# A change to a kernel

A Trainium2 kernel in Tile. Each change is traced through the code before it is run; then its result is given, and at the end why.

## The inputs

From the reference program:

~~~python
D_MODEL = 1024
BATCH = 1
SEQ = 256
DEPTH = 1
HEAD_DIM = 64
MIX_WIDTH = D_MODEL
FOX_WIDTH = MIX_WIDTH // 2
SB_WIDTH = MIX_WIDTH - FOX_WIDTH
N_FOX_HEADS = FOX_WIDTH // HEAD_DIM
N_SB_HEADS = SB_WIDTH // HEAD_DIM
IN_PROJ_WIDTH = 3 * FOX_WIDTH + 3 * SB_WIDTH + N_FOX_HEADS
Q_BLOCK = 128
N_MEM = 256
N_XATTN_HEADS = 4
XATTN_HEAD_DIM = D_MODEL // N_XATTN_HEADS
N_GROUPS = 4
EXPERTS_PER_GROUP = 4
N_EXPERTS = N_GROUPS * EXPERTS_PER_GROUP
TOP_K_IN_GROUP = 2
D_FF_EXPERT = D_MODEL // 4
EPS = 1e-6
DEPTH_2 = 2
GRID_W = 64
CTX_LEN = 256
GROUP_W = D_MODEL // N_GROUPS
A_HEADS = GROUP_W // HEAD_DIM
A_KV_HEADS = A_HEADS // 2
A_WINDOW = 128
BLK = 128
CONV_CH = GROUP_W
CONV_K = 31
C_HEADS = GROUP_W // HEAD_DIM
C_QK_DIM = HEAD_DIM // 2
C_V_DIM = HEAD_DIM
D_HEADS = GROUP_W // HEAD_DIM
NA_KH = 8
NA_KW = 16
FFN_HIDDEN = -(-8 * D_MODEL // (3 * 256)) * 256
IN_WIDTH = sum(PROJ_SIZES)
SPLIT_IDX = tuple(int(v) for v in np.cumsum(PROJ_SIZES)[:-1])
def setup_inputs(seed=0):
    out = dict(first_inputs(seed))
    for name, value in second_inputs(seed + 1).items():
        if name != "x":
            out[name + "_2"] = value
    return out
def setup_inputs(seed=0):
    import zlib
    import numpy as np
    out = dict(_drawn_inputs(seed))
    spreads = {}
    factors = {'norm_fox_out': 2.826,
     'norm_sb_out': 2.811,
     'norm_xattn': 8.0,
     'norm_mem': 8.0,
     'norm_ffn': 3.066,
     'b_router_group': 195.369,
     'b_router_expert': 6.523,
     'attn_sink_2': 34.484,
     'conv_b_2': 8.0,
     'conv_ln_g_2': 10.114,
     'conv_ln_b_2': 50.886,
     'diff_lq1_2': 8.0,
     'diff_lk1_2': 8.0,
     'diff_lq2_2': 7.302,
     'diff_lk2_2': 8.0,
     'diff_subln_g_2': 11.863,
     'na_rpb_2': 44.591,
     'norm_final': 7.928,
     'norm2_g_2': 3.949}
    for name, (base, spread) in spreads.items():
        noise = np.random.default_rng([zlib.crc32(name.encode()), seed]).standard_normal(out[name].shape)
        drawn = base * np.exp(spread * noise) if base else spread * noise
        out[name] = __import__('jax').numpy.asarray(drawn.astype(out[name].dtype))
    for name, factor in factors.items():
        out[name] = (out[name] * factor).astype(out[name].dtype)
    return out
~~~

## The kernel

This version passes the check below. Parts that the changes do not touch are left out, as marked.

~~~python
import math
import numpy as np
import concourse.bass as bass
import concourse.tile as tile
from concourse import mybir
F32 = mybir.dt.float32
F32R = mybir.dt.float32r
BF = mybir.dt.bfloat16
I32 = mybir.dt.int32
AF = mybir.ActivationFunctionType
ALU = mybir.AluOpType
AX = mybir.AxisListType
PS = bass.MemoryType.PSUM
P = 128
D = 1024
T = 256
KC = 8
NEG = -1e30
EPS = 1e-6
FF = 2816
# ... lines 21 to 26 stand in the diff
    i = np.arange(P)
    c = {}
    c["ident"] = (i[:, None] == i[None, :]).astype(np.float32)
# ... lines 30 to 52 left out
    dmask = np.tile(dm, (2, 4))
    def rope(dim):
# ... lines 55 to 64 left out
    cc, sc = rope(32)
    four = np.broadcast_to(np.array([4, 3, 2, 1], np.float32), (P, 4))
    slots = np.broadcast_to(np.arange(1, 65, dtype=np.float32), (P, 64))
    fold = (i[:, None] % 64 == np.arange(64)[None, :]).astype(np.float32)
    masks = np.concatenate([c["cmask"], c["lmask"], c["smask"], dmask], axis=1)
    adasel = (i[:, None] % 32 == np.arange(2)[None, :]).astype(np.float32)
    return np.concatenate([base, four, slots, fold, adasel, ca, sa, cc, sc, masks], axis=1)
NBASE = P * len(_CONST) + 134
NCONST = NBASE + 4 * T
# ... lines 74 to 84 left out
def _layout(inp):
# ... lines 86 to 92 left out
    def put(name, a):
        nonlocal off
        a = np.ascontiguousarray(a).reshape(P, -1)
        _SMALL[name] = (off, a.shape[1])
        off += a.shape[1]
        cols.append(a)
# ... lines 99 to 110 left out
    for l in range(2):
# ... lines 112 to 120 left out
        put(f"subln_{l}", np.tile(g["diff_subln_g_2"][l], 2))
# ... lines 122 to 130 left out
    gu = np.concatenate([g["w_exp_gate"][0], g["w_exp_up"][0]], axis=2).reshape(16, 2, 4, P, 512)
# ... lines 132 to 139 left out
    for l in range(2):
        out[f"w_ada_{l}"] = _pack(g["w_ada_2"][l], 256)
        out[f"w_in2_{l}"] = _pack(g["w_in_2"][l][:, pin], 256)
        out[f"w_out2_{l}"] = _pack(g["w_out_2"][l][pout], 256)
        out[f"w_g_{l}"] = _pack(g["w_gate_2"][l], 256)
        out[f"w_u_{l}"] = _pack(g["w_up_2"][l], 256)
# ... lines 146 to 152 stand in the diff
    def __init__(self, nc, tc, ins, out, small):
        self.nc, self.tc, self.ins, self.out, self.small_at = nc, tc, ins, out, small
        self.n_ev = 0
    cur = ""
    def mark(self, label):
        if label[:1] != "+":
            self.cur = label
        if self.marks is not None:
            self.marks.append((self.nc.next_id(), label))
    def sm(self, name, i=None, n=1):
        o, w = self.small_at[name]
        if i is None:
            return self.small[:, o:o + w]
        return self.small[:, o + i:o + i + n]
    def cst(self, name):
        i = _CONST.index(name)
        return self.const[:, i * P:(i + 1) * P]
    @staticmethod
    def kt(t, n=T):
        return t.rearrange("p (k n) -> p k n", n=n)
    def mm(self, ps, a, b, start, stop):
        self.nc.tensor.matmul(ps, a, b, start=start, stop=stop, skip_group_check=True)
    def bank(self, pool, name):
        return pool.tile([P, 512], F32, name=name)
    def act_pair(self, pool, n=KC, tag="x", w=T):
        return tuple(pool.tile([P, n, w], F32R, name=tag + s) for s in "hl")
    def evict(self, out, ps):
        self.n_ev += 1
        if self.n_ev % 2:
            self.nc.scalar.copy(out, ps)
        else:
            self.nc.vector.tensor_copy(out, ps)
    def split(self, hi, lo, src):
        self.nc.scalar.copy(hi, src)
        self.nc.vector.tensor_sub(lo, src, hi.bitcast(F32))
    def wtile(self, src, kc, cw):
        nc = self.nc
        w = []
        n = kc // 2 * cw
        for i in range(2):
            r = self.wraw.tile([P, 1024], F32, name="wraw")[:, :n]
            nc.sync.dma_start(r, src[:, i * n:i * n + n])
            hi = self.whi.tile([P, 1024], F32R, name="whi")
            lo = self.wlo.tile([P, 1024], F32R, name="wlo")
            nc.scalar.copy(hi[:, :n], r)
            nc.vector.tensor_sub(lo[:, :n], r, hi[:, :n].bitcast(F32))
            hv, lv = self.kt(hi[:, :n], cw), self.kt(lo[:, :n], cw)
            w += [(hv[:, k], lv[:, k]) for k in range(kc // 2)]
        return w
# ... lines 202 to 212 left out
        ps = self.bank(*(pool or (self.ps_mm, "mm")))
# ... lines 214 to 216 left out
        ps = self.bank(self.ps_mm, "mm")
# ... lines 218 to 222 left out
    def rstd(self, ps, inv):
        nc = self.nc
        a = self.st.tile([P, T], F32, name="rs_a")
        y = self.st.tile([P, T], F32, name="rs_y")
        u = self.st.tile([P, T], F32, name="rs_u")
        nc.scalar.activation(u, ps, AF.Ln, scale=inv, bias=self.eps)
        nc.scalar.activation(y, u, AF.Exp, scale=-0.5)
        nc.vector.tensor_scalar(a, ps, -0.5 * inv, -0.5 * EPS, op0=ALU.mult, op1=ALU.add)
        nc.vector.tensor_mul(u, a, y)
        nc.vector.tensor_mul(u, u, y)
        nc.vector.scalar_tensor_tensor(y, u, 1.5, y, op0=ALU.add, op1=ALU.mult)
        return y
    def sumsq(self, x, kc, lhs):
        nc = self.nc
        ps = self.bank(self.ps_t, "pt")[:, :T]
        for h in range(0, kc, 2):
            n = min(2, kc - h)
            sq = self.kt(self.sq.tile([P, 2 * T], F32, name="sq")[:, :n * T])
            nc.scalar.activation(sq, x[:, h:h + n], AF.Square)
            parts = [sq[:, i] for i in range(n)]
            if h + 2 < kc:
                red = self.sq.tile([P, T], F32, name="red")
                nc.vector.tensor_add(red, parts[0], parts[1])
                parts = [red]
            for i, p in enumerate(parts):
                self.mm(ps, lhs, p, h == 0 and i == 0, h + 2 >= kc and i == n - 1)
        return ps
    def norm(self, x, kc, gain, act, keep=None):
# ... lines 251 to 260 left out
    def norm_mod(self, x, gs, sh, act):
        nc = self.nc
        r = self.rstd(self.sumsq(x, KC, self.ones), 1.0 / D)
        for k in range(KC):
            y = self.yt.tile([P, T], F32, name="ym")
            hi, lo = act[0][:, k], act[1][:, k]
            nc.vector.scalar_tensor_tensor(y, x[:, k], gs(k), r, op0=ALU.mult, op1=ALU.mult)
            nc.scalar.activation(hi, y, AF.Identity, bias=sh(k))
            nc.vector.scalar_tensor_tensor(lo, y, sh(k), hi.bitcast(F32), op0=ALU.add, op1=ALU.subtract)
    def norm_out(self, x, gain):
        nc = self.nc
        r = self.rstd(self.sumsq(x, KC, self.ones), 1.0 / D)
        for k in range(KC):
            nc.vector.scalar_tensor_tensor(x[:, k], x[:, k], gain(k), r, op0=ALU.mult, op1=ALU.mult)
    def soft(self, ss, nk, sink=None, scale=1.0):
        nc = self.nc
        n = len(ss)
        nm = self.tiny.tile([P, 16], F32, name="nm")
        mx, sm, r, t = (nm[:, 4 * i:4 * i + n] for i in range(4))
        ps = []
# ... lines 281 to 298 left out
        ps = self.bank(self.ps_t, "pt")
        for j, b in enumerate(blocks):
            self.nc.tensor.transpose(ps[:, j * P:(j + 1) * P], b, self.cst("ident"))
# ... lines 302 to 315 left out
    def pv(self, po, qt, v, pT):
# ... lines 317 to 319 left out
    def run(self, stop=None):
        nc, tc = self.nc, self.tc
        from contextlib import ExitStack
        with ExitStack() as st:
# ... lines 324 to 332 left out
            self.ctx = k.tile([P, KC, T], F32, name="ctx")
            self.small = k.tile([P, self.ins["small"].shape[1]], F32, name="small")
            self.const = k.tile([P, NBASE], F32, name="const")
# ... lines 336 to 345 left out
            nc.vector.tensor_copy(self.constb[:, 0:P], self.cst("ident"))
            self.identb, self.cmask, self.lmask, self.smask = (self.constb[:, i * P:(i + 1) * P] for i in range(4))
            self.dmask = self.constb[:, 4 * P:]
            o = len(_CONST) * P
            self.four = self.const[:, o:o + 4]
            self.slots = self.const[:, o + 4:o + 68]
            self.fold = self.const[:, o + 68:o + 132]
            self.adasel = self.const[:, o + 132:o + 134]
# ... lines 354 to 387 stand in the diff
        for name, n in (("mm", 2), ("s", 3), ("t", 2), ("o", 1)):
            setattr(self, "ps_" + name, st.enter_context(self.tc.tile_pool(name=f"ps_{name}_{tag}", bufs=n, space=PS, **PSW)))
    def finish(self):
# ... lines 391 to 407 stand in the diff
        with tc.tile_pool(name="m1", bufs=1) as m:
            xn = self.act_pair(m)
            wf = self.kt(self.sm("w_f"), 8)
            pf = self.bank(self.ps_s, "s")
            def gates(h, y):
                for tt in range(2):
                    for k in range(2):
# ... lines 415 to 421 stand in the diff
            nc.scalar.activation(f[:, 1], f[:, 0], AF.Abs)
            nc.scalar.activation(f[:, 2], f[:, 1], AF.Exp, scale=-1.0)
            nc.scalar.activation(f[:, 1], f[:, 2], AF.Ln, bias=1.0)
            nc.vector.scalar_tensor_tensor(f[:, 3], f[:, 0], 0.0, f[:, 1], op0=ALU.min, op1=ALU.subtract)
            pc = self.bank(self.ps_t, "pt")
            self.mm(pc[0:8, 0:P], f[:, 3, 0:8], self.cst("tri"), True, True)
            self.mm(pc[0:8, P:2 * P], f[:, 3, 0:8], self.ones, False, False)
            self.mm(pc[0:8, P:2 * P], f[:, 3, 8:16], self.cst("tri"), False, True)
            ncT = m.tile([8, T], F32, name="ncT")
            nc.scalar.mul(ncT, pc[0:8, 0:T], -1.0)
            masks = self.wraw.tile([P, 1024], F32, name="wraw")
            nc.sync.dma_start(masks[:, 0:NMASK], self.ins["const"][:, NCONST:])
            nc.vector.tensor_copy(self.constb[:, P:], masks[:, 0:NMASK])
            oc = m.tile([P, KC, T], F32, name="oc")
            for side in range(2):
                self.mark("m1")
# ... lines 438 to 464 stand in the diff
        self.mark("fox")
        for c in range(2):
            po = self.bank(self.ps_o, "po")
            h = 4 * half + 2 * c
            for qt in range(2):
                nk = P * (qt + 1)
                ss = [self.bank(self.ps_s, "s")[:, :nk] for i in range(2)]
                for i, s in enumerate(ss):
                    bs = slice(64 * i, 64 * i + 64)
                    mm(s, q[bs, c, qt * P:qt * P + P], k[bs, c, :nk], True, False)
                for i, s in enumerate(ss):
                    mm(s, self.cst("ident")[0:8, h + i:h + i + 1].to_broadcast([8, P]), ncT[:, :nk], False, False)
                    mm(s[:, nk - P:nk], self.identb, self.cmask, False, True)
# ... lines 478 to 483 stand in the diff
        ntri = self.cst("ntri")
        self.mark("sb")
        for c in range(2):
            po = self.bank(self.ps_o, "po")
            pT = self.pt.tile([P, 2, 4, P], F32, name="pT").rearrange("p h n q -> p h (n q)")
            zs = [self.bank(self.ps_s, "s") for i in range(2)]
            for ks, qs, zc in ((0, 0, slice(0, T)), (P, P, slice(T, T + P))):
                for i, z in enumerate(zs):
                    bs = slice(64 * i, 64 * i + 64)
                    mm(z[:, zc], k[bs, c, ks:ks + P], q[bs, c, qs:T], ks == 0, False)
            for i, z in enumerate(zs):
# ... lines 495 to 500 left out
                nc.scalar.activation(a, a, AF.Ln, bias=1.0)
# ... lines 502 to 504 left out
                mm(z[:, T:384], ntri, sp[:, T:384], False, True)
                nc.scalar.activation(pT[:, i, 0:384], z[:, 0:384], AF.Exp)
            for j, w0, w1, o in ((0, 0, T, slice(0, T)), (1, T, 384, slice(P, T))):
# ... lines 508 to 518 stand in the diff
        self.mv = self.b1.tile([P, 2, D], F32, name="mv")
        for t in range(4):
            self.evict(self.mk[:, 2 * t:2 * t + 2], self.kt(self.fpair(self.wtile(self.ins["w_xkv"][t], KC, 256), mn)))
            yield
        for t in range(4):
            ps = self.tpair(self.wtile(self.ins["w_xkv"][4 + t], KC, 256), mn)
            self.evict(self.mv[:, :, t * T:(t + 1) * T], self.kt(ps))
            yield
    def xattn(self):
        nc, tc = self.nc, self.tc
        mm = self.mm
        self.mark("xa")
# ... lines 531 to 537 stand in the diff
            ox = self.act_pair(m)
            k, v = self.mk, self.mv
            self.mark("xatt")
            for h in range(4):
                pT = self.pt.tile([P, 2, 4, P], F32, name="pT").rearrange("p h n q -> p (h n q)")
                ss = [self.bank(self.ps_s, "s") for qt in range(2)]
                for qt, s in enumerate(ss):
                    for j in range(2):
                        mm(s[:, :T], q[:, 2 * h + j, qt * P:qt * P + P], k[:, 2 * h + j], j == 0, j == 1)
                ps, r = self.soft(ss, T, scale=0.0625)
                for qt, p in enumerate(ps):
                    nc.vector.tensor_scalar(p[:, :T], p[:, :T], r[:, qt:qt + 1], None, op0=ALU.mult)
                self.transp(pT[:, 0:512], [p[:, kc * P:kc * P + P] for kc in range(2) for p in ps])
                pT = self.kt(pT[:, 0:512])
                po = self.bank(self.ps_o, "po")
                for j in range(2):
# ... lines 554 to 563 stand in the diff
        nc = self.nc
        mm = self.mm
        self.mark("route")
        b1 = self.b1
        wr = self.kt(self.sm("w_router"), 20)
        ps = self.bank(self.ps_s, "s")
        self.xt = tuple(b1.tile([P, 2, D], F32R, name=nm) for nm in ("mk", "mv"))
        def use(h, y):
            for tt in range(2):
                for k in range(2):
                    mm(ps[:, tt * 20:tt * 20 + 20], y[:, k, tt * P:tt * P + P], wr[:, h + k],
                       tt == 0 and h + k == 0, h + k == KC - 1)
            pt = self.bank(self.ps_t, "pt")
            for tt in range(2):
                for k in range(2):
# ... lines 579 to 584 stand in the diff
        lg = r[:, :, 0:20]
        V.tensor_add(lg, self.kt(ps[:, 0:40], 20), self.sm("b_router").rearrange("p (o n) -> p o n", o=1).to_broadcast([P, 2, 20]))
        bc = lambda v, n=4: v.to_broadcast([P, 2, n])
# ... lines 588 to 590 left out
        def first_max(val, mx, oh, t1, t2):
            V.tensor_reduce(mx, val, axis=AX.X, op=ALU.max)
            V.tensor_tensor(t1, val, bc(mx), op=ALU.is_equal)
# ... lines 594 to 602 left out
        V.tensor_reduce(t2, t1, axis=AX.X, op=ALU.add)
# ... lines 604 to 614 left out
        V.tensor_scalar(t2, ex, 1.0, None, op0=ALU.add)
# ... lines 616 to 622 left out
        gate, sel = a(64, 16), a(80, 16)
        V.tensor_mul(cells(sel), grid(og, True), grid(o1, False))
        V.tensor_mul(cells(gate), grid(og, True), grid(t1, False))
        self.gate = b1.tile([P, 2, 16, 2], F32R, name="gate")
        V.tensor_copy(self.gate[:, :, :, 0], gate)
        V.tensor_sub(self.gate[:, :, :, 1], gate, self.gate[:, :, :, 0].bitcast(F32))
        ps = self.bank(self.ps_t, "pt")
# ... lines 630 to 641 left out
    def moe(self):
        nc, tc = self.nc, self.tc
        self.mark("moe")
        with tc.tile_pool(name="moe", bufs=1) as self.mp, tc.tile_pool(name="ps_y", bufs=1, space=PS, **PSW) as self.ps_y, \
                tc.tile_pool(name="ps_r", bufs=4, space=PS, **PSW) as self.ps_r:
            self.moe_round(0)
            most = nc.values_load(self.most[0:1, 0:1], min_val=0, max_val=T)
            with tc.If(most > 64):
                self.moe_round(1)
                with tc.If(most > 128):
                    self.moe_round(2)
                    with tc.If(most > 192):
                        self.moe_round(3)
        self.exp_tables()
    def moe_round(self, r):
        nc, mp = self.nc, self.mp
# ... lines 658 to 665 stand in the diff
            pos = mp.tile([P, 2, 16], F32, name="pos")
            V.tensor_scalar(pos, self.pos, -64.0 * r, None, op0=ALU.add)
        for tt in range(2):
            V.tensor_tensor(G[:, tt], pos[:, tt].rearrange("p (e o) -> p e o", o=1).to_broadcast([P, 16, 64]),
# ... lines 670 to 699 stand in the diff
            nc.gpsimd.tensor_copy(gd.rearrange("p t (h s) -> p t h s", h=2),
# ... lines 701 to 753 stand in the diff
            V.tensor_add(xs, xs, self.kt(yps[j]))
    def ada_prep(self):
        nc = self.nc
        c = self.sm("c")
        e = self.work.tile([P, 16], F32, name="cs_e")
        self.cs = self.keep.tile([P, KC, 32], F32, name="cs")
# ... lines 760 to 763 left out
    def ada_tiles(self):
        nc = self.nc
        mm = self.mm
        for l in range(2):
            for t in range(24):
                yield
                ps = self.bank(self.ps_mm, "mm")
                row = self.work.tile([P, T], F32, name="adarow", bufs=1)
                for h in range(2):
                    raw = self.kt(self.wraw.tile([P, 1024], F32, name="wraw"))
                    nc.sync.dma_start(raw, self.kt(self.ins[f"w_ada_{l}"][t])[:, 4 * h:4 * h + 4])
                    for g in range(4):
                        mm(ps[32 * g:32 * g + 32, 0:T], self.cs[:, 4 * h + g], raw[:, g], h == 0, h == 1)
                self.evict(row, ps[:, 0:T])
                pf = self.bank(self.ps_t, "pt")
# ... lines 779 to 781 left out
                b = self.sm(f"b_ada_{l}", c0, 2)
                a = self.ada[l][t // 4][:, c0 % 8:c0 % 8 + 2]
                up = lambda v: v.rearrange("p (c o) -> p c o", o=1).to_broadcast([P, 2, 2])
                nc.vector.tensor_add(a, pf[:, 0:4].rearrange("p (c s) -> p c s", s=2), up(b))
                if t // 4 in (1, 4):
                    g = self.sm(f"norm{1 if t // 4 == 1 else 2}_{l}", c0 % 8, 2)
                    nc.vector.scalar_tensor_tensor(a, a, 1.0, up(g), op0=ALU.add, op1=ALU.mult)
    def ad(self, l, which, s):
        return lambda c: self.ada[l][which][:, c, s:s + 1]
    def kv_tiles(self, pool, tag):
        kv = {}
        kv["ka"] = pool.tile([P, 1, T], F32, name=tag + "ka")
        kv["va"] = pool.tile([P, 2, P], F32, name=tag + "va")
        for g in "cd":
            kv["k" + g] = pool.tile([P, 2, T], F32, name=tag + "k" + g)
            kv["v" + g] = pool.tile([P, 2, T], F32, name=tag + "v" + g)
        return kv
    def ctx_chain(self):
# ... lines 800 to 815 stand in the diff
                o = res[:, 2 * t + c]
# ... lines 817 to 851 stand in the diff
        res = [(self.x, 0), (self.ctx, 1)][:2 - l]
        n = T * len(res)
        with tc.tile_pool(name=f"ffn{l}", bufs=1) as m:
            act = self.act_pair(m, w=n)
# ... lines 856 to 868 stand in the diff
                        else:
                            ps += [self.bank(pool, b) for c in range(2)]
                            self.fgemm(ps, w, act)
                    for i in range(len(pg)):
                        s = self.work.tile([P, 512], F32, name="silu")
                        nc.scalar.activation(s, pg[i], AF.Silu)
                        nc.vector.tensor_mul(s, s, pu[i])
                        k = 2 // len(pg)
                        sl = slice(cp + i * k, cp + i * k + k)
                        self.split(hh[:, sl], hl[:, sl], self.kt(s, n))
                for oc in range(8):
                    w = self.wtile(self.ins[f"w_d_{l}{hf}"][oc], nc_, P)
                    ps = self.bank(self.ps_mm, "mm")
                    self.fgemm([ps[:, :n]], w, (hh, hl))
# ... lines 883 to 904 stand in the diff
        act = streams[0][0]
        roped = streams[0][2]
        nk = T * len(kvs)
        def qproj(t, scale, which):
            q = m.tile([P, 2, T], F32, name=tag + "q", bufs=2)
            ps = self.fpair(W(t), act)
            if roped and which is not None:
                self.rope(q, ps, scale, which)
# ... lines 913 to 927 left out
        def scores(q, g, c, rows, qt, more=None):
            ss = [self.bank(self.ps_s, "s") for _ in rows]
            kc = 0 if g == "a" else c
            more = more or (lambda i: ())
# ... lines 932 to 945 left out
        acc = m.tile([P, 2, T], F32, name=tag + "acc")
        nc.vector.memset(ub[:, :, 0:15], 0.0)
        nc.vector.memset(ub[:, :, T + 15:T + 30], 0.0)
        e = self.work.tile([P, 512], F32, name="silu")
# ... lines 950 to 961 left out
        lam = m.tile([P, 8], F32, name=tag + "lam")
# ... lines 963 to 975 left out
        yield
        for c in range(2):
            po = self.bank(self.ps_o, "po")
            for qt in range(2):
                ps, r = self.soft(scores(q, "c", c, [slice(b, b + 32) for b in range(0, P, 32)], qt), nk)
                for i in range(0, 4, 2):
                    p0, p1 = ps[i][:, :nk], ps[i + 1][:, :nk]
# ... lines 983 to 993 stand in the diff
        w = W(1)
        for a, kv, rp, _ in streams:
            ps = self.fpair(w, a)
            vaf = self.work.tile([P, 512], F32, name="silu")[:, :T]
            self.evict(vaf, ps[:, T:2 * T])
            if rp:
                self.rope(kv["ka"], ps, 1.0, 0)
# ... lines 1001 to 1003 left out
        yield
        q = qproj(0, 0.125, 0)
        yield
        for c in range(2):
            po = self.bank(self.ps_o, "po")
            for qt in range(2):
                o = P * (1 - qt)
# ... lines 1011 to 1018 stand in the diff
        q = qproj(7, 0.125, None)
        yield
        vproj(9, "d")
        yield
        self.mark(tag + "LN")
        ps = self.bank(self.ps_t, "pt")
        for c in range(2):
            mm(ps[:, :T], self.ones, acc[:, c], c == 0, c == 1)
        mu = self.sq.tile([P, T], F32, name="red")
        nc.scalar.mul(mu, ps[:, :T], 1.0 / 256)
        for c in range(2):
            nc.vector.tensor_sub(acc[:, c], acc[:, c], mu)
        r = self.rstd(self.sumsq(acc, 2, self.ones), 1.0 / 256)
        for c in range(2):
            nc.vector.tensor_mul(acc[:, c], acc[:, c], r)
            nc.vector.tensor_scalar(acc[:, c], acc[:, c], self.sm(f"conv_ln_g_{l}", c), self.sm(f"conv_ln_b_{l}", c),
# ... lines 1035 to 1055 stand in the diff
        nc.scalar.activation(out, out, AF.Exp)
        nc.scalar.activation(out, out, AF.Ln, bias=1.0)
        nc.scalar.activation(out, out, AF.Exp, scale=-1.0)
def kernel(**inputs):
    import concourse.bacc as _bacc
    from concourse.bass_utils import run_bass_kernel_spmd as _run
    arrays = _layout(inputs)
    nc = _bacc.Bacc("TRN2", target_bir_lowering=False, num_devices=1, dynamic_dma_scratch_size=1024)
    ins = {k: nc.dram_tensor(f"in_{k}", v.shape, mybir.dt.from_np(v.dtype), kind="ExternalInput").ap() for k, v in arrays.items()}
# ... lines 1065 to 1071 left out
~~~

## The check

Each version is built for the chip and then run in the instruction-level simulator with its race detector on. The run must end, and the outputs must be finite and agree with the reference within bounds. A version can fail by a data race, a semaphore race, a deadlock, NaN or inf, wrong values, a read of memory that it has not written, or a refusal by the build. The simulator fills memory that was never written with NaN and refuses most reads of bytes that still belong to an earlier tile. Tile gives a tile its slot at its first write; tiles of one tag take their slots in the order in which the code first writes them, while other ready work may be reordered; a deadlock over slots is found when the kernel is built.

## Change 1, to the kernel above

~~~diff
--- before.py
+++ after.py
@@ -21,6 +21,9 @@
 NF = FF // P
 LATE = 1500
 PSW = dict(reuse_waits="tile")
+PLAN = {"n0": "aaaa", "q00": "a", "k00": "a", "v00": "ammmmm", "q01": "a", "k01": "a", "v01": "ammmmm", "q10": "a", "k10": "a", "v10": "acc",
+        "q11": "a", "k11": "a", "v11": "acc", "o": "aa", "x": "cc", "h3": "cccc", "r": "ccccc", "n1": "aa", "y0": "aaaa",
+        "y0.13": "aaaaaaaaaa", "F0": "aaaa", "F0.4": "aa", "F0.8": "aa", "y1": "aaaa"}
 FSPLIT = (((0, 8), (8, 8), (16, 6)), ((0, 12), (12, 10)))
 _CONST = ["ident", "ntri", "tri", "perm_a", "perm_c", "blk64"]
 def _constants():
@@ -146,7 +149,7 @@
         for i, (c0, n) in enumerate(FSPLIT[l]):
             out[f"w_d_{l}{i}"] = _pack(g["w_down_2"][l][c0 * P:(c0 + n) * P], P)
         b = g["na_rpb_2"][l][:, dr, dc]
-        out[f"rpb_{l}"] = np.ascontiguousarray(b.reshape(4, 2, P, T).transpose(2, 0, 1, 3)).reshape(P, 8 * T)
+        out[f"rpb_{l}"] = np.ascontiguousarray(b.reshape(2, 2, 2, P, T).transpose(3, 0, 2, 1, 4)).reshape(P, 8 * T)
     return out
 class Net:
     marks = None
@@ -354,34 +357,36 @@
             self.ada = [[k.tile([P, KC, 2], F32, name=f"ada{l}{i}") for i in range(6)] for l in range(2)]
             self.exp_tables()
             self.ada_prep()
-            self.gens = {"ada": self.ada_tiles()}
-            with tc.tile_pool(name="b1", bufs=1) as self.b1:
-                with ExitStack() as ps:
-                    self.cc = ps.enter_context(tc.tile_pool(name="cc", bufs=1))
-                    self.psum(ps, "a")
-                    self.gens["mem"] = self.mem_kv()
-                    self.gens["ctx"] = self.ctx_chain()
-                    self.mixer1()
-                    if stop == "mix":
+            self.gens = {"a": self.ada_tiles()}
+            with tc.tile_pool(name="cc", bufs=1) as self.cc:
+                with tc.tile_pool(name="b1", bufs=1) as self.b1:
+                    with ExitStack() as ps:
+                        self.psum(ps, "a")
+                        self.gens["m"] = self.mem_kv()
+                        self.gens["c"] = self.ctx_chain()
+                        self.mixer1()
+                        if stop == "mix":
+                            return self.finish()
+                        self.xattn()
+                        if stop == "xattn":
+                            return self.finish()
+                        self.route()
+                    self.moe()
+                    if stop == "moe":
                         return self.finish()
-                    self.xattn()
-                    if stop == "xattn":
-                        return self.finish()
-                    self.route()
-                    self.run_all("ctx")
-                self.moe()
-                if stop == "moe":
-                    return self.finish()
-            self.psum(st, "b")
-            self.rp = pool("rope", 1)
-            self.rope_t = self.rp.tile([P, 4, T], F32, name="rope_t")
-            nc.sync.dma_start(self.rope_t, self.kt(self.ins["const"][:, NBASE:NCONST]))
-            self.norm_out(self.x, lambda c: self.sm("norm_final", c))
-            self.fill("ada", 5)
-            for l in range(2):
-                self.layer(l, stop)
-                if stop and stop.startswith(f"l{l}"):
-                    return self.finish()
+                self.psum(st, "b")
+                self.norm_out(self.x, lambda c: self.sm("norm_final", c))
+                self.at("n1")
+                self.mix(0)
+            if stop == "l0mix":
+                return self.finish()
+            self.ffn(0)
+            if stop == "l0x":
+                return self.finish()
+            self.mix(1)
+            if stop == "l1mix":
+                return self.finish()
+            self.ffn(1)
             self.norm_out(self.x, lambda c: self.sm("final_g", c))
             self.finish()
     def psum(self, st, tag):
@@ -391,17 +396,14 @@
         self.nc.sync.dma_start(self.kt(self.out), self.x)
     def exp_tables(self):
         self.nc.scalar.preload_act_table_set("natural_log_exp_and_others")
-    def fill(self, name, n):
-        g = self.gens[name]
-        self.mark("+" + name)
-        for _ in range(n):
-            try:
-                next(g)
-            except StopIteration:
-                break
+    def at(self, site):
+        for g in PLAN.get(site, ""):
+            self.fill(g, 1)
+    def fill(self, g, n=10 ** 6):
+        self.mark({"a": "+ada", "m": "+mem", "c": "+ctx"}[g])
+        for _, _ in zip(range(n), self.gens[g]):
+            pass
         self.mark(self.cur)
-    def run_all(self, name):
-        self.fill(name, 10 ** 6)
     def mixer1(self):
         nc, tc = self.nc, self.tc
         self.mark("m1")
@@ -415,7 +417,7 @@
                         self.mm(pf[:, tt * 8:tt * 8 + 8], y[:, k, tt * P:tt * P + P], wf[:, h + k],
                                 tt == 0 and h + k == 0, h + k == KC - 1)
             self.norm(self.x, KC, lambda c: self.sm("norm_mix", c), xn, gates)
-            self.fill("ada", 4)
+            self.at("n0")
             f = m.tile([P, 4, 16], F32, name="f")
             for tt in range(2):
                 nc.vector.tensor_add(f[:, 0, tt * 8:tt * 8 + 8], pf[:, tt * 8:tt * 8 + 8], self.sm("b_forget"))
@@ -438,27 +440,28 @@
                 W = lambda i: self.wtile(self.ins["w_in"][side * 6 + i], KC, 256)
                 for half in range(2):
                     q, kk, v = (m.tile([P, 2, T], F32, name=nm, bufs=2) for nm in "qkv")
+                    sh = f"{side}{half}"
                     nc.scalar.mul(q, self.kt(self.fpair(W(half), xn)), 0.125)
-                    self.fill("ada", 1)
+                    self.at("q" + sh)
                     self.evict(kk, self.kt(self.fpair(W(2 + half), xn)))
-                    self.fill("ada", 1)
+                    self.at("k" + sh)
                     self.evict(v, self.kt(self.tpair(W(4 + half), xn)))
-                    self.fill("ada", 1)
-                    self.fill(*(("ctx", 3) if side else ("mem", 5)))
+                    self.at("v" + sh)
                     (self.fox if side == 0 else self.stick)(q, kk, v, oc[:, side * 4:side * 4 + 4], ncT, half)
-            self.fill("ctx", 2)
+            self.fill("m")
             self.mark("m1out")
             mx = self.act_pair(m)
             for side in range(2):
                 s = slice(side * 4, side * 4 + 4)
                 self.norm(oc[:, s], 4, lambda c: self.sm("norm_out", side * 4 + c), (mx[0][:, s], mx[1][:, s]))
-            self.fill("ada", 2)
+            self.at("o")
             self.proj_add("w_out", mx)
     def proj_add(self, name, act):
         for t in range(4):
             ps = self.fpair(self.wtile(self.ins[name][t], KC, 256), act)
             xs = self.x[:, 2 * t:2 * t + 2]
             self.nc.vector.tensor_add(xs, xs, self.kt(ps))
+            self.at(f"{name}{t}")
     def fox(self, q, k, v, oc, ncT, half):
         nc = self.nc
         mm = self.mm
@@ -478,6 +481,7 @@
                 pT = self.weigh(*self.soft(ss, nk), qt + 1)
                 self.pv(po, qt, [[v[:, j, c * P + b:c * P + b + 64] for b in (0, 64)] for j in range(qt + 1)], pT)
             self.evict(oc[:, 2 * half + c], po[:, 0:T])
+            self.at(f"f{half}{c}")
     def stick(self, q, k, v, oc, ncT, half):
         nc = self.nc
         mm = self.mm
@@ -508,11 +512,12 @@
                 for i in range(2):
                     mm(po[64 * i:64 * i + 64, o], v[:, j, c * P + 64 * i:c * P + 64 * i + 64], pT[:, i, w0:w1], j == 0, j == 1)
             self.evict(oc[:, 2 * half + c], po[:, 0:T])
+            self.at(f"s{half}{c}")
     def mem_kv(self):
         nc = self.nc
         mem = self.b1.tile([P, KC, T], F32, name="mk")
         nc.sync.dma_start(mem, self.kt(self.ins["mem"]))
-        mn = self.act_pair(self.b1, tag="f")
+        mn = self.act_pair(self.cc, tag="f")
         self.norm(mem, KC, lambda c: self.sm("norm_mem", c), mn)
         yield
         self.mk = self.b1.tile([P, KC, T], F32, name="mk")
@@ -531,7 +536,7 @@
         with tc.tile_pool(name="xa", bufs=1) as m:
             xn = self.act_pair(m)
             self.norm(self.x, KC, lambda c: self.sm("norm_xattn", c), xn)
-            self.fill("ctx", 2)
+            self.at("x")
             q = m.tile([P, KC, T], F32, name="q")
             for t in range(4):
                 self.evict(q[:, 2 * t:2 * t + 2], self.kt(self.fpair(self.wtile(self.ins["w_xq"][t], KC, 256), xn)))
@@ -554,10 +559,8 @@
                     for kc in range(2):
                         mm(po[:, j * T:(j + 1) * T], v[:, kc, h * T + j * P:h * T + j * P + P], pT[:, kc], j == 0 and kc == 0, kc == 1)
                 s = slice(2 * h, 2 * h + 2)
-                o = self.kt(self.work.tile([P, 512], F32, name="silu"))
-                self.evict(o, self.kt(po))
-                self.split(ox[0][:, s], ox[1][:, s], o)
-            self.fill("ctx", 4)
+                self.split(ox[0][:, s], ox[1][:, s], self.kt(po))
+                self.at(f"h{h}")
             self.mark("xo")
             self.proj_add("w_xo", ox)
     def route(self):
@@ -579,6 +582,7 @@
                     nc.tensor.transpose(pt[:, tt * T + k * P:tt * T + k * P + P], y[:, k, tt * P:tt * P + P], self.cst("ident"))
             self.split(self.xt[0][:, :, h * P:h * P + T], self.xt[1][:, :, h * P:h * P + T], self.kt(pt))
         self.norm(self.x, KC, lambda c: self.sm("norm_ffn", c), None, use)
+        self.at("r")
         V = nc.vector
         r = b1.tile([P, 2, 128], F32, name="route")
         a = lambda o, n=4: r[:, :, o:o + n]
@@ -658,8 +662,6 @@
         mm = self.mm
         V = nc.vector
         rot = lambda: self.bank(self.ps_r, "r")
-        ident = mp.tile([P, P], F32R, name="identr")
-        V.tensor_copy(ident, self.cst("ident"))
         G = mp.tile([P, 2, 16, 64], F32R, name="G")
         pos = self.pos
         if r:
@@ -670,30 +672,33 @@
                             self.slots.rearrange("p (o s) -> p o s", o=1).to_broadcast([P, 16, 64]), op=ALU.is_equal)
         yps = [self.bank(self.ps_y, f"y{j}") for j in range(4)]
         gs = mp.tile([P, 16], F32, name="gs")
+        def raws(src):
+            out = []
+            for i in range(2):
+                raw = self.wraw.tile([P, 1024], F32, name="wraw")
+                nc.sync.dma_start(raw, src[:, i * 1024:i * 1024 + 1024])
+                out.append(raw)
+            return out
         def gather(g):
-            pool, nms = (self.b1, ("fh", "fl")) if g % 2 == 0 else (mp, ("xg0", "xg1"))
-            out = []
-            for half in range(2):
-                xg = pool.tile([P, 4, 512], F32R, name=nms[half])
-                for k in range(4):
-                    ps = rot()
-                    c = (4 * half + k) * P
+            xg = mp.tile([P, KC, T], F32, name="xg", bufs=2)
+            for k in range(0, KC, 2):
+                ps = rot()
+                for i in range(2):
+                    c = (k + i) * P
                     for hl in range(2):
                         for tt in range(2):
-                            mm(ps[:, hl * T:hl * T + T], self.xt[hl][:, tt, c:c + P], G[:, tt, 4 * g:4 * g + 4],
-                               hl == 0 and tt == 0, tt == 1)
-                    self.evict(xg[:, k].rearrange("p (e h s) -> p h e s", e=4, h=2), ps.rearrange("p (h e s) -> p h e s", h=2, e=4))
-                out += [xg[:, k].rearrange("p (e c) -> p e c", e=4) for k in range(4)]
-            return out
+                            mm(ps[:, i * T:i * T + T], self.xt[hl][:, tt, c:c + P], G[:, tt, 4 * g:4 * g + 4],
+                               i == 0 and hl == 0 and tt == 0, hl == 1 and tt == 1)
+                self.evict(xg[:, k:k + 2], self.kt(ps))
+            return xg
         def up(e, xg):
-            e4 = e % 4
             pg = rot()
-            w = self.wtile(self.ins["w_egu"][e, 0], 4, 512) + self.wtile(self.ins["w_egu"][e, 1], 4, 512)
-            for k, (wh, wl) in enumerate(w):
-                mm(pg, xg[k][:, e4], wh, k == 0, False)
-                mm(pg, xg[k][:, e4], wl, False, k == KC - 1)
+            w = raws(self.ins["w_egu"][e, 0]) + raws(self.ins["w_egu"][e, 1])
+            for k in range(KC):
+                h = 64 * (k % 2)
+                mm(pg[h:h + 64], xg[:, k, (e % 4) * 64:(e % 4) * 64 + 64], self.kt(w[k // 2], 512)[:, k % 2], k < 2, k >= KC - 2)
             gu = self.work.tile([P, 512], F32, name="silu")
-            nc.scalar.copy(gu, pg)
+            self.evict(gu, pg)
             return gu
         def mid(e, gu):
             gd = mp.tile([P, 2, P], F32R, name="gd", bufs=2)
@@ -701,53 +706,53 @@
                                   G[:, :, e].bitcast(F32).rearrange("p t (o s) -> p t o s", o=1).to_broadcast([P, 2, 2, 64]))
             pS = rot()
             for tt in range(2):
-                mm(pS[:, tt * P:tt * P + P], gd[:, tt], ident, tt == 0, True)
-                mm(pS[:, T:T + 2], gd[:, tt], self.gate[:, tt, e], False, tt == 1)
+                nc.tensor.transpose(pS[:, tt * P:tt * P + P], gd[:, tt].bitcast(F32), self.cst("ident"))
+            for tt in range(2):
+                mm(pS[:, T:T + 2], gd[:, tt], self.gate[:, tt, e], tt == 0, tt == 1)
             S = mp.tile([P, T], F32R, name="S", bufs=2)
             self.evict(S, pS[:, 0:T])
             V.tensor_reduce(gs[:, e:e + 1], pS[:, T:T + 2], axis=AX.X, op=ALU.add)
             pt = rot()
             for c in range(4):
-                mm(pt[:, c * 64:c * 64 + 64], gu[:, c * P:c * P + P], self.fold, c == 0, True)
-            s = mp.tile([P, P], F32, name="sl", bufs=2)
-            hid = mp.tile([P, 2, 2, 64], F32R, name="hid", bufs=2)
-            nc.scalar.activation(s, pt[:, 0:P], AF.Silu)
-            V.tensor_mul(s, s, pt[:, P:2 * P])
-            self.split(hid[:, :, 0], hid[:, :, 1], self.kt(s, 64))
+                nc.tensor.transpose(pt[:, c * P:c * P + P], gu[:, c * P:c * P + P], self.cst("ident"))
+            pv = pt.rearrange("p (c h s) -> p c h s", h=2, s=64)
+            half = mp.tile([P, 4, 64], F32, name="half")
+            s = mp.tile([P, 4, 64], F32, name="sl")
+            nc.scalar.copy(half, pv[:, :, 0])
+            V.tensor_add(s, half, pv[:, :, 1])
+            hid = mp.tile([P, 2, 64], F32, name="hid", bufs=2)
+            nc.scalar.activation(hid, s[:, 0:2], AF.Silu)
+            V.tensor_mul(hid, hid, s[:, 2:4])
             return S, hid
         def down(e, hid):
-            w = self.wtile(self.ins["w_ed"][e], 2, D)
-            out = []
-            for half in range(2):
-                hs = slice(half * 512, half * 512 + 512)
-                pd = rot()
-                for c, (wh, wl) in enumerate(w):
-                    hc = hid[:, c].rearrange("p h s -> p (h s)")
-                    mm(pd, hc, wh[:, hs], c == 0, False)
-                    mm(pd, hc, wl[:, hs], False, c == 1)
-                oh = mp.tile([P, 512], F32R, name="oh", bufs=2)
-                ol = mp.tile([P, 512], F32R, name="ol", bufs=2)
-                nc.scalar.mul(oh, pd, gs[:, e:e + 1])
-                V.scalar_tensor_tensor(ol, pd, gs[:, e:e + 1], oh.bitcast(F32), op0=ALU.mult, op1=ALU.subtract)
-                out.append((oh, ol))
-            return out
+            w = raws(self.ins["w_ed"][e])
+            pd = rot()
+            for c in range(2):
+                for h in range(2):
+                    mm(pd[64 * h:64 * h + 64], hid[:, c], w[c][:, h * 512:h * 512 + 512], c == 0, c == 1)
+            oh = mp.tile([P, 512], F32R, name="oh", bufs=2)
+            ol = mp.tile([P, 512], F32R, name="ol", bufs=2)
+            nc.scalar.mul(oh, pd, gs[:, e:e + 1])
+            V.scalar_tensor_tensor(ol, pd, gs[:, e:e + 1], oh.bitcast(F32), op0=ALU.mult, op1=ALU.subtract)
+            return oh, ol
         def scatter(e, S, out):
-            for half, (oh, ol) in enumerate(out):
-                for k in range(4):
-                    y = yps[2 * half + k // 2][:, (k % 2) * T:(k % 2) * T + T]
-                    mm(y, oh[:, k * P:k * P + P], S, e == 0 and k % 2 == 0, False)
-                    mm(y, ol[:, k * P:k * P + P], S, False, e == 15)
+            for k in range(4):
+                for i, o in enumerate(out):
+                    for h in range(2):
+                        hs = slice(64 * h, 64 * h + 64)
+                        mm(yps[2 * h + k // 2][:, (k % 2) * T:(k % 2) * T + T], o[hs, k * P:k * P + P], S[hs],
+                           e == 0 and k % 2 == 0 and i == 0, e == 15 and i == 1)
         xg, gus, mids = {0: gather(0)}, {}, {}
-        for e in range(18):
+        for e in range(17):
             if e < 16:
                 gus[e] = up(e, xg[e // 4])
-            if 1 <= e <= 16:
+            if e:
                 out = down(e - 1, mids[e - 1][1])
             if e < 16:
                 if e % 4 == 1 and e < 12:
                     xg[e // 4 + 1] = gather(e // 4 + 1)
                 mids[e] = mid(e, gus[e])
-            if 1 <= e <= 16:
+            if e:
                 scatter(e - 1, mids[e - 1][0], out)
         for j in range(4):
             xs = self.x[:, 2 * j:2 * j + 2]
@@ -800,16 +805,16 @@
         self.kvc = self.kv_tiles(self.keep, "c")
         nc = self.nc
         nc.sync.dma_start(self.ctx, self.kt(self.ins["ctx"]))
-        act = self.act_pair(self.b1, tag="f")
+        act = self.act_pair(self.cc, tag="f")
         self.norm_mod(self.ctx, self.ad(0, 1, 1), self.ad(0, 0, 1), act)
         yield
         ycat = self.cc.tile([P, KC, T], F32, name="ycat")
-        yield from self.mixer2(0, self.cc, [(act, self.kvc, False, True)], [self.kvc], ycat, "+")
-        mx = self.act_pair(self.b1, tag="f")
-        yield from self.out2(0, ycat, mx, self.ctx, 1)
-    def out2(self, l, ycat, mx, res, s):
+        yield from self.mixer2(0, self.cc, [(act, self.kvc, False, True)], [self.kvc], lambda k, n, v: self.evict(ycat[:, k:k + n], v), "+")
+        mx = self.act_pair(self.cc, tag="f")
         for k in range(0, KC, 2):
             self.split(mx[0][:, k:k + 2], mx[1][:, k:k + 2], ycat[:, k:k + 2])
+        yield from self.out2(0, mx, self.ctx, 1)
+    def out2(self, l, mx, res, s):
         for t in range(4):
             ps = self.fpair(self.wtile(self.ins[f"w_out2_{l}"][t], KC, 256), mx)
             for c in range(2):
@@ -817,35 +822,31 @@
                 self.nc.vector.scalar_tensor_tensor(o, ps[:, c * T:(c + 1) * T], self.ad(l, 2, s)(2 * t + c), o,
                                                     op0=ALU.mult, op1=ALU.add)
             yield
-    def layer(self, l, stop):
+    def mix(self, l):
         nc, tc = self.nc, self.tc
         self.mark("n1")
         with tc.tile_pool(name=f"l{l}", bufs=1) as lp:
+            self.rope_t = lp.tile([P, 4, T], F32, name="rope_t")
+            nc.sync.dma_start(self.rope_t, self.kt(self.ins["const"][:, NBASE:NCONST]))
+            act = self.act_pair(lp)
+            self.norm_mod(self.x, self.ad(l, 1, 0), self.ad(l, 0, 0), act)
+            kvx = self.kv_tiles(lp, "x")
+            streams = [(act, kvx, True, True)]
+            if l:
+                act_c = self.act_pair(lp, tag="c")
+                self.norm_mod(self.ctx, self.ad(l, 1, 1), self.ad(l, 0, 1), act_c)
+                self.kvc = self.kv_tiles(self.keep, "c")
+                streams += [(act_c, self.kvc, False, False)]
+            self.at(f"y{l}")
+            mx = self.act_pair(lp, tag="m")
+            put = lambda k, n, v: self.split(mx[0][:, k:k + n], mx[1][:, k:k + n], v)
+            for i, _ in enumerate(self.mixer2(l, lp, streams, [kvx, self.kvc], put, "")):
+                self.at(f"y{l}.{i}")
+            self.mark("wout2")
+            for i, _ in enumerate(self.out2(l, mx, self.x, 0)):
+                self.at(f"w{l}.{i}")
             if l == 0:
-                act = self.act_pair(lp)
-                self.norm_mod(self.x, self.ad(l, 1, 0), self.ad(l, 0, 0), act)
-                kvx = self.kv_tiles(lp, "x")
-                streams = [(act, kvx, True, True)]
-            else:
-                act = self.act_pair(lp)
-                act_c = self.act_pair(lp, tag="c")
-                self.norm_mod(self.x, self.ad(l, 1, 0), self.ad(l, 0, 0), act)
-                self.norm_mod(self.ctx, self.ad(l, 1, 1), self.ad(l, 0, 1), act_c)
-                kvx = self.kv_tiles(lp, "x")
-                self.kvc = self.kv_tiles(self.keep, "c")
-                streams = [(act, kvx, True, True), (act_c, self.kvc, False, False)]
-            self.fill("ada", 4)
-            ycat = lp.tile([P, KC, T], F32, name="ycat")
-            for _ in self.mixer2(l, lp, streams, [kvx, self.kvc], ycat, ""):
-                pass
-            self.fill("ada", 10)
-            self.mark("wout2")
-            mx = self.act_pair(lp)
-            for _ in self.out2(l, ycat, mx, self.x, 0):
-                pass
-        if stop == f"l{l}mix":
-            return
-        self.ffn(l)
+                self.fill("c")
     def ffn(self, l):
         nc, tc = self.nc, self.tc
         self.mark("ffn")
@@ -856,13 +857,14 @@
             for r, s in res:
                 ts = slice(s * T, s * T + T)
                 self.norm_mod(r, self.ad(l, 4, s), self.ad(l, 3, s), (act[0][:, :, ts], act[1][:, :, ts]))
-            self.fill("ada", 4)
+            self.at(f"F{l}")
             for hf, (c0, nc_) in enumerate(FSPLIT[l]):
                 hh, hl = self.act_pair(m, FSPLIT[l][0][1], "h", n)
                 for cp in range(0, nc_, 2):
                     t = (c0 + cp) // 2
                     pg, pu = [], []
                     for ps, nm, pool, b in ((pg, "w_g", self.ps_mm, "mm"), (pu, "w_u", self.ps_s, "s")):
+                        self.at(f"F{l}.{t}" if nm == "w_g" else "")
                         w = self.wtile(self.ins[f"{nm}_{l}"][t], KC, 256)
                         if n == T:
                             ps.append(self.fpair(w, act, (pool, b)))
@@ -883,22 +885,20 @@
                     for r, s in res:
                         o = r[:, oc]
                         nc.vector.scalar_tensor_tensor(o, ps[:, s * T:s * T + T], self.ad(l, 5, s)(oc), o, op0=ALU.mult, op1=ALU.add)
-                if l == 0:
-                    self.fill("ada", 2)
         self.exp_tables()
     def rope(self, dst, ps, scale, which):
         nc = self.nc
         nch = dst.shape[1]
         n = nch * T
         cos, sin = (self.rope_t[:, i:i + 1].to_broadcast([P, nch, T]) for i in (2 * which, 2 * which + 1))
-        raw = self.rp.tile([P, 512], F32, name="rope", bufs=2)[:, :n]
+        raw = self.work.tile([P, 512], F32, name="silu")[:, :n]
         nc.scalar.mul(raw, ps[:, :n], scale)
         pr = self.bank(self.ps_t, "pt")
         self.mm(pr[:, :n], self.cst("perm_c" if which else "perm_a"), raw, True, True)
         nc.vector.tensor_mul(dst, self.kt(raw), cos)
         nc.vector.tensor_mul(self.kt(raw), self.kt(pr[:, :n]), sin)
         nc.vector.tensor_add(dst, dst, self.kt(raw))
-    def mixer2(self, l, m, streams, kvs, ycat, tag):
+    def mixer2(self, l, m, streams, kvs, put, tag):
         nc = self.nc
         mm = self.mm
         W = lambda t: self.wtile(self.ins[f"w_in2_{l}"][t], KC, 256)
@@ -983,11 +983,12 @@
                     nc.vector.tensor_scalar(p1, p1, r[:, i + 1:i + 2], lam[:, 2:3], op0=ALU.mult, op1=ALU.mult)
                     nc.vector.scalar_tensor_tensor(p0, p0, r[:, i:i + 1], p1, op0=ALU.mult, op1=ALU.subtract)
                 self.pv(po, qt, values("c", c), self.weigh(ps[0::2], None, nk // P))
-                yield
-            o = ycat[:, 4 + c]
-            self.evict(o, po[:, 0:T])
-            rr = self.rstd(self.sumsq(ycat[:, 4 + c:5 + c], 1, self.cst("blk64")), 1.0 / 64)
-            nc.vector.scalar_tensor_tensor(o, o, lam[:, 3:4], rr, op0=ALU.mult, op1=ALU.mult)
+            o = self.kt(self.yt.tile([P, T], F32, name="ym"))
+            self.evict(o, self.kt(po[:, 0:T]))
+            rr = self.rstd(self.sumsq(o, 1, self.cst("blk64")), 1.0 / 64)
+            nc.vector.scalar_tensor_tensor(o[:, 0], o[:, 0], lam[:, 3:4], rr, op0=ALU.mult, op1=ALU.mult)
+            put(4 + c, 1, o)
+            yield
         self.mark(tag + "A")
         sink = m.tile([P, 4], F32, name=tag + "sink")
         nc.vector.tensor_scalar(sink, self.sm(f"sink_{l}"), -1.0, None, op0=ALU.mult)
@@ -1011,8 +1012,8 @@
                 more = (lambda i: [(slice(o, o + P), self.identb, self.lmask if qt else self.cmask)]) if roped else None
                 ps, r = self.soft(scores(q, "a", c, heads, qt, more), nk, (self.sm(f"sink_{l}")[:, c::2], sink[:, c::2]))
                 self.pv(po, qt, values("a", c), self.weigh(ps, r, nk // P))
-                yield
-            self.evict(ycat[:, c], po[:, 0:T])
+            put(c, 1, self.kt(po[:, 0:T]))
+            yield
         self.mark(tag + "D")
         kproj(8, "d", None)
         yield
@@ -1035,21 +1036,21 @@
                                     op0=ALU.mult, op1=ALU.add)
         e = self.work.tile([P, 512], F32, name="silu")
         self.sigmoid(e, acc.rearrange("p c t -> p (c t)"))
-        nc.vector.tensor_mul(ycat[:, 2:4], acc, self.kt(e))
+        nc.vector.tensor_mul(acc, acc, self.kt(e))
+        put(2, 2, acc)
         self.mark(tag + "D")
         for c in range(2):
             po = self.bank(self.ps_o, "po")
-            if roped:
-                bias = m.tile([P, 4, T], F32, name="bias")
-                nc.sync.dma_start(bias, self.kt(self.ins[f"rpb_{l}"])[:, 4 * c:4 * c + 4])
             for qt in range(2):
                 more = None
                 if roped:
-                    more = lambda i: [(slice(0, T), self.cst("ident"), bias[:, 2 * i + qt]), (slice(0, T), self.identb, self.dmask)]
+                    bias = m.tile([P, 2, T], F32, name="bias")
+                    nc.sync.dma_start(bias, self.kt(self.ins[f"rpb_{l}"])[:, 4 * c + 2 * qt:4 * c + 2 * qt + 2])
+                    more = lambda i: [(slice(0, T), self.cst("ident"), bias[:, i]), (slice(0, T), self.identb, self.dmask)]
                 ps, r = self.soft(scores(q, "d", c, heads, qt, more), nk)
                 self.pv(po, qt, values("d", c), self.weigh(ps, r, nk // P))
-                yield
-            self.evict(ycat[:, 6 + c], po[:, 0:T])
+            put(6 + c, 1, self.kt(po[:, 0:T]))
+            yield
     def sigmoid(self, out, x):
         nc = self.nc
         nc.vector.tensor_scalar(out, x, -1.0, 40.0, op0=ALU.mult, op1=ALU.min)
~~~

### Trace

1. Hunks in order.
 - `PLAN` maps sites to generator steps (`a`, `m`, `c`).
 - `rpb_{l}` is packed in another order.
 - `run` keeps pool `cc` alive through MoE and layer 0; `rope_t` moves to the layer pool.
 - `fill`/`at` replace the counted fills.
 - The `f` pair moves from `b1` to `cc`.
 - xattn splits straight from PSUM bank `po`.
 - MoE: `xg`, `raws`, 64-row half-array matmuls, transposes in `mid`, and `down`/`scatter` by halves.
 - `ctx_chain`/`mix` pass a `put` callback to `mixer2`.
 - `ffn` gets sites `F{l}` and `F{l}.{t}` and loses `self.fill("ada", 2)`.
 - `rope` scratch takes tag `silu`; `bias` is half as big, one per `qt`.

2. Semantics of `fill`. `for _, _ in zip(range(n), self.gens[g])` with n=1 takes 0 from the range, then one step of the generator. On the next trip the range is exhausted first, so the generator is not advanced again. Each letter is exactly one step. In `ada_tiles`, `yield` stands before the work of each tile, so N steps finish N-1 tiles. 48 tiles need 49 steps.

3. Early need of ada. `n0` 4, then `q00`, `k00`, `v00` bring 7; `q01`, `k01`, `v01` bring 10; `q10`, `k10` and the `a` of `v10` bring 13. Twelve tiles (0 to 11) are done when the first `c` runs. `ctx_chain` reads `ad(0, 1, 1)` and `ad(0, 0, 1)`, tiles 0 to 7, and `out2` reads `ad(0, 2, ..)`, tiles 8 to 11. This closes.

4. Memory pair. `v00` and `v01` give 10 steps of `m`; `mem_kv` yields 1+4+4=9 times, so it has ended before `ctx_chain` takes the `f` tags of `cc`. No reader of the memory pair follows in code, and `self.fill("m")` is a no-op.

5. Does the context K/V exist before `mix(0)`? Steps of `c`: 2+2+2+4+5=15, one for the norm and 14 within `mixer2`. The printed yields from the one after `lam` onwards number 1+2+2+2+3+2=12; some earlier ones stand in left-out lines. With h earlier yields, the one after `vproj(9, "d")` has index h+9, which the fifteenth step (index 13) reaches if h is at most 4. The deciding lines are left out, so this stays open and carries no verdict.

6. `rpb`. `reshape(2, 2, 2, P, T)` has axes c, i, qt, P, T; `transpose(3, 0, 2, 1, 4)` gives P, c, qt, i, T. The block is 4c+2qt+i, and the DMA reads `4 * c + 2 * qt` for 2 blocks, used as `bias[:, i]`. For c=1, qt=0, i=1 that is block 5, head 3. Correct.

7. MoE `up`. For k=0 the output is `pg[0:64]` with start; for k=1 `pg[64:128]` with start. These are different quadrants, and the PSUM page of the Trainium skill says `first_mm` clears only the quadrants written, so the k=0 bits survive. k=6 and k=7 stop them. `w[k // 2]` with two 512-wide chunks per 1024-column raw matches the 2048 columns of `w_egu[e, 0]`. Both operands are F32.

8. `mid`. The two transposes write `pS[:, 0:256]`; then the matmul at T:T+2 starts with tt=0. It clears bits, not data, so the transposed data remains. tt=1 accumulates. The four transposes into `pt` fill 512 columns; each 128-column block c holds 64 slots of half 0 and 64 of half 1. `nc.scalar.copy(half, pv[:, :, 0])` then `V.tensor_add(s, half, pv[:, :, 1])` gives their sum with one PSUM input on the Vector engine. Legal and correct.

9. `down` and `scatter`. `pd[64 * h:...]` holds output columns of half h. `gs` is a per-partition gate over 128 rows because `gd` repeats each slot with h=2. In `scatter`, h=0 reads rows 0 to 63 into `yps[0]`, `yps[1]`, and h=1 reads rows 64 to 127 into `yps[2]`, `yps[3]`. Could two row tiles hit one bank, which the PSUM page warns of? `yps[2 * h + k // 2]` keeps them in separate banks. Start is set for e=0, even k, i=0: k=0 clears the bank and k=1 overwrites clear bits. Closed.

10. Gather. `ps` holds two K-chunks, hi and lo summed into the same columns; start only on the very first. i=1 finds clear bits. The `xg` two-slot ring takes gathers 0,1,2,3 and is read in order. Closed.

11. Slots. `raws` in `up` asks four `wraw` tiles before any matmul; the DMA into a reused slot waits for matmuls on an older tile, which do not need the newer one. `rope` takes a `silu` slot while `vaf` is live, so the two need a slot each. No cycle is printed. Space cannot be totalled, since pool sizes are left out.

12. xattn split. `nc.scalar.copy(hi, src)` and `tensor_sub(lo, src, hi)` both read bank `po`; the second depends on `hi`, so the two engines do not overlap on it.

13. Late need of ada. Continue the count of step 3: `q11`, `k11`, `v11` bring 16; `o` 18; `n1` 20; `y0` 24; `y0.13` 34 if that index is reached; `F0` 38; `F0.4` 40; `F0.8` 42; `y1` 46. Is any site met twice? Layer 0 has t = 0..3, 4..7, 8..10, and only the `w_g` trip calls the site, so `F0.4` and `F0.8` occur once each. Every other site occurs once. No `F1`, `w1.*` or `y1.*` key exists in `PLAN`, and no final `self.fill("a")` is printed; the only full drains are `fill("m")` and `fill("c")`. A left-out unchanged line cannot hold the old `fill("ada", ..)`, because the key `"ada"` no longer exists in either dictionary.

14. Meaning of 46 steps: 45 tiles, global 0 to 44. Layer 1 has tiles t=0 to 20. In `ffn(1)`, `ad(1, 4, s)` and `ad(1, 3, s)` need t=12 to 19: written. `ad(1, 5, s)(oc)` for oc=0..7 needs t=20 to 23, two columns each (`c0 % 8:c0 % 8 + 2`). Only t=20 ran, so columns 2 to 7 of `ada[1][5]` have no writer.

15. Check against the passing code: 4+12+2+5+4+10+4+6+4=51 steps by the layer 1 mixer, above 49, so the old version did finish. The new plan drops three of the initial five, two of the per-`hf` six, the ten of layer 1's mixer and the four of layer 1's FFN. The disagreement is real.

16. The read: in `ffn(1)`, `nc.vector.scalar_tensor_tensor(o, ps[...], self.ad(l, 5, s)(oc), o, ...)` with l=1, oc=2 takes `ada[1][5][:, 2, 0:1]` as a scalar. The `keep`-side tile was allocated for `ada`, column 2 was never written, and it holds the simulator's NaN fill. This occurs on every schedule.

17. Ranking. The missing last three ada tiles are certain and independent of timing; step 5 is merely open. The bank and quadrant uses of MoE close. The first failure expected is the read of the unwritten part of `ada[1][5]` in the second FFN; if the read itself were let through, NaN would appear in `x`.

Verdict before the run: it reads memory that it has not written, or goes out of bounds (chance of passing: 4 in 100).

### Result

The version read memory that it had not written, or went out of bounds.

~~~text
RuntimeError: Attempt to read data for sbuf tensor ada15_113 (id: 24) accessed memory that's uninitialized
~~~

## Trying a fix

Steps 13 to 16 found this fault: `ada15_113` is the tile named `ada15`, thus `ada[1][5]`, of which only tile t=20 of 20 to 23 is written. `PLAN` holds 46 letters `a`, and 49 are needed; site `F1`, already called before the down projection, can supply three.

~~~diff
--- before.py
+++ after.py
@@ -24,5 +24,5 @@
 PLAN = {"n0": "aaaa", "q00": "a", "k00": "a", "v00": "ammmmm", "q01": "a", "k01": "a", "v01": "ammmmm", "q10": "a", "k10": "a", "v10": "acc",
         "q11": "a", "k11": "a", "v11": "acc", "o": "aa", "x": "cc", "h3": "cccc", "r": "ccccc", "n1": "aa", "y0": "aaaa",
-        "y0.13": "aaaaaaaaaa", "F0": "aaaa", "F0.4": "aa", "F0.8": "aa", "y1": "aaaa"}
+        "y0.13": "aaaaaaaaaa", "F0": "aaaa", "F0.4": "aa", "F0.8": "aa", "y1": "aaaa", "F1": "aaa"}
 FSPLIT = (((0, 8), (8, 8), (16, 6)), ((0, 12), (12, 10)))
 _CONST = ["ident", "ntri", "tri", "perm_a", "perm_c", "blk64"]
~~~

The three steps raise the count from 46 to 49, so global tiles 45 to 47 fill columns 2 to 7 of `ada[1][5]` before the first down projection reads them. `F1` stands where `F0` already ran tiles in the same pools, and no tag and no larger tile is added, so space is unchanged. The remaining risk is a wrong value in the rewritten MoE or mixer, which this read could have hidden. Chance of passing: 90 in 100.

The patched version passed the check.

The run confirms that 49 steps supply the missing gains; the patched version was not run on a chip. The patch cures the fault: tiles 45 to 47 are now written ahead of the down projection that reads them. It takes back no hunk of the change, only three of the four steps dropped at layer 1's FFN. Three more letters in `"y1"` would be another place. The other hunks passed together, and no run tested one alone.

## Why change 1 failed

The deciding rule is in the code: a generator emits only what its steps reach, and with `yield` ahead of the work the last tile needs one step more than there are tiles. Before the change, the fixed fills exceeded that need by the fill ahead of layer 1's mixer, so no drain was needed. A chip would be harmed too, since no instruction writes those gains and the down projection's output would be scaled by leftover bytes before it is added to the residual (not run).

The trace in hindsight. Steps 13 and 14 decided it, with steps 2 and 15 supplying the `yield` ahead of the work and the old count of 51, and they hold. Step 13 counted the ten letters of `y0.13` only on a condition, because some yields of `mixer2` are left out. The message settles that: without them 32 steps give 31 tiles ahead of layer 1's `norm_mod`, and `ada[1][1]` would lack its last tile and be read earlier, in `norm_mod`. Step 1 reaches too far where it keeps pool `cc` alive through layer 0: the pool closes after `mix(0)`, ahead of `ffn(0)`; the fault does not turn on it. Step 5's doubt about the context K/V and step 11's about space rested on left-out lines; the patched version keeps those lines, so the check shows no failure there, though that settles nothing about a chip.

To carry over. When fixed fill counts for a generator are replaced by a plan, add up the steps before each consumer and compare them with the number of work items that this consumer needs done, allowing for whether `yield` stands before or after the work and whether a drain stands ahead of that consumer.
